# A change to a kernel

A Trainium2 kernel in Tile. Each change is traced through the code before it is run; then its result is given, and at the end why.

## The inputs

From the reference program:

~~~python
D_MODEL = 2048
BATCH = 1
SEQ = 1024
DEPTH = 1
N_MIXERS = 4
MIX_WIDTH = D_MODEL
RMS_EPS = 1e-6
NEG_INF = -1e30
S5_GROUP = 16
S5_GROUPS = MIX_WIDTH // S5_GROUP
S5_STATE = 64
S5_DT_MIN = 1e-3
S5_DT_MAX = 1e-1
DIFF_HEADS = 16
DIFF_HEAD_DIM = MIX_WIDTH // (2 * DIFF_HEADS)
Q_BLOCK = 128
MOBA_HEADS = 16
MOBA_HEAD_DIM = MIX_WIDTH // MOBA_HEADS
MOBA_BLOCK = 256
MOBA_TOPK = 3
MOBA_Q_CHUNK = 16
SWA_Q_HEADS = 32
SWA_KV_HEADS = 4
SWA_HEAD_DIM = MIX_WIDTH // SWA_Q_HEADS
SWA_WINDOW = 128
kernel_name = 'hybrid_s5_diff_moba_swa_trunk'
_drawn_inputs = setup_inputs
def setup_inputs(seed: int = 0) -> dict:
    key = jax.random.key(seed)
    ks = jax.random.split(key, 32)
    f32 = jnp.float32
    d, e = D_MODEL, MIX_WIDTH
    n_a, n_b, n_c, n_d = (_n_layers_of(0), _n_layers_of(1), _n_layers_of(2), _n_layers_of(3))
    g, p, c = S5_GROUPS, S5_STATE, S5_GROUP
    def nrm(k, shape, scale):
        return jax.random.normal(k, shape, f32) * scale
    swa_cols = SWA_Q_HEADS * SWA_HEAD_DIM + 2 * SWA_KV_HEADS * SWA_HEAD_DIM + e
    n_idx = jnp.arange(p, dtype=f32)
    return {
        'x': nrm(ks[0], (BATCH, SEQ, d), 1.0),
        'pre_norm': 1.0 + nrm(ks[1], (DEPTH, d), 0.02),
        'post_norm': 1.0 + nrm(ks[2], (DEPTH, d), 0.02),
        's5_w_in': nrm(ks[3], (n_a, d, 2 * e), d ** -0.5),
        's5_a_re': -0.5 + nrm(ks[4], (n_a, g, p), 0.01),
        's5_a_im': math.pi * n_idx + nrm(ks[5], (n_a, g, p), 0.01),
        's5_log_dt': jax.random.uniform(ks[6], (n_a, g), f32, math.log(S5_DT_MIN), math.log(S5_DT_MAX)),
        's5_b_re': nrm(ks[7], (n_a, g, p, c), (2 * c) ** -0.5),
        's5_b_im': nrm(ks[8], (n_a, g, p, c), (2 * c) ** -0.5),
        's5_c_re': nrm(ks[9], (n_a, g, c, p), 0.5),
        's5_c_im': nrm(ks[10], (n_a, g, c, p), 0.5),
        's5_d': nrm(ks[11], (n_a, e), 1.0),
        's5_w_glu': nrm(ks[12], (n_a, e, e), e ** -0.5),
        's5_b_glu': nrm(ks[13], (n_a, e), 0.01),
        's5_w_out': nrm(ks[14], (n_a, e, d), e ** -0.5),
        'diff_w_in': nrm(ks[15], (n_b, d, 4 * e), d ** -0.5),
        'diff_lq1': nrm(ks[16], (n_b, DIFF_HEAD_DIM), 0.1),
        'diff_lk1': nrm(ks[17], (n_b, DIFF_HEAD_DIM), 0.1),
        'diff_lq2': nrm(ks[18], (n_b, DIFF_HEAD_DIM), 0.1),
        'diff_lk2': nrm(ks[19], (n_b, DIFF_HEAD_DIM), 0.1),
        'diff_subln': 1.0 + nrm(ks[20], (n_b, 2 * DIFF_HEAD_DIM), 0.02),
        'diff_w_out': nrm(ks[21], (n_b, e, d), e ** -0.5),
        'moba_w_in': nrm(ks[22], (n_c, d, 4 * e), d ** -0.5),
        'moba_w_out': nrm(ks[23], (n_c, e, d), e ** -0.5),
        'swa_w_in': nrm(ks[24], (n_d, d, swa_cols), d ** -0.5),
        'swa_sinks': nrm(ks[25], (n_d, SWA_Q_HEADS), 0.5),
        'swa_w_out': nrm(ks[26], (n_d, e, d), e ** -0.5),
    }
def setup_inputs(seed=0):
    import zlib
    import numpy as np
    out = dict(_drawn_inputs(seed))
    spreads = {}
    factors = {'post_norm': 3.904, 's5_a_re': 8.0, 's5_b_glu': 8.0}
    for name, (base, spread) in spreads.items():
        noise = np.random.default_rng([zlib.crc32(name.encode()), seed]).standard_normal(out[name].shape)
        drawn = base * np.exp(spread * noise) if base else spread * noise
        out[name] = jnp.asarray(drawn.astype(out[name].dtype))
    for name, factor in factors.items():
        out[name] = (out[name] * factor).astype(out[name].dtype)
    return out
~~~

## The kernel

This version passes the check below. Parts that the changes do not touch are left out, as marked.

~~~python
import math
from collections import deque
from contextlib import ExitStack
import concourse.bass as bass
import concourse.tile as tile
from concourse import mybir
from concourse._compat import with_exitstack
F32 = mybir.dt.float32
F32R = mybir.dt.float32r
I32 = mybir.dt.int32
AF = mybir.ActivationFunctionType
OP = mybir.AluOpType
AX = mybir.AxisListType
EPS = 1e-6
NS = 8
NK = 128
GC = 16
# ... lines 18 to 33 left out
    op(v.tensor_scalar, r, n, -0.693359375, None, op0=OP.mult)
    op(v.tensor_tensor, r, r, xc, op=OP.add)
    op(v.tensor_scalar, p, n, 2.12194440e-4, None, op0=OP.mult)
    op(v.tensor_tensor, r, r, p, op=OP.add)
    _poly(op, v, p, r, [1.9875691500e-4, 1.3981999507e-3, 8.3334519073e-3, 4.1665795894e-2,
                        1.6666665459e-1, 5.0000001201e-1])
    op(v.tensor_tensor, p, p, r, op=OP.mult)
    op(v.tensor_tensor, p, p, r, op=OP.mult)
    op(v.tensor_tensor, p, p, r, op=OP.add)
    op(v.tensor_scalar, p, p, 1.0, None, op0=OP.add)
    op(v.tensor_scalar, e, n, 127.0, 2.0 ** 23, op0=OP.add, op1=OP.mult)
    op(v.tensor_tensor, out, p, e.bitcast(F32), op=OP.mult)
def _rsqrt(nc, pool, dst, var, tag, n=1, k=1.0, meanwhile=None):
    v = nc.vector
    r = pool.tile([128, n], F32, name=tag + "_r")
    t = pool.tile([128, n], F32, name=tag + "_t")
    nc.scalar.activation(r, var, AF.Sqrt)
    if meanwhile is not None:
        meanwhile()
    v.reciprocal(r, r)
    v.tensor_tensor(t, r, r, op=OP.mult)
    v.tensor_tensor(t, t, var, op=OP.mult)
    v.tensor_scalar(t, t, -0.5 * k, 1.5 * k, op0=OP.mult, op1=OP.add)
    v.tensor_tensor(dst, r, t, op=OP.mult)
@with_exitstack
def s5_trunk_kernel(ctx: ExitStack, tc: tile.TileContext, x, pre_norm, post_norm, w_in, a_re, a_im,
                    log_dt, b_re, b_im, c_re, c_im, d_skip, w_glu, b_glu, w_out, out):
    nc = tc.nc
    v, act, pe = nc.vector, nc.scalar, nc.tensor
    D = x.shape[2]
    KT = D // 128
    G = D // GC
    HB = G // 4
    E2 = 2 * D
    x, out = x[0], out[0]
    w_in, w_glu, w_out = w_in[0], w_glu[0], w_out[0]
    consts = ctx.enter_context(tc.tile_pool(name="consts", bufs=1))
    actp = ctx.enter_context(tc.tile_pool(name="acts", bufs=4 * KT))
    wp = ctx.enter_context(tc.tile_pool(name="weights", bufs=3))
    ev = ctx.enter_context(tc.tile_pool(name="evac", bufs=3))
    ps = ctx.enter_context(tc.tile_pool(name="psum", bufs=4, space=bass.MemoryType.PSUM))
    dram = ctx.enter_context(tc.tile_pool(name="scratch", bufs=1, space=bass.MemoryType.DRAM))
# ... lines 76 to 95 stand in the diff
                       ap=[[n, GC], [GC * n, 8], [1, 512]])
    def load_piece(i, ahead=False):
# ... lines 98 to 119 stand in the diff
            hv = h.rearrange("p (j c g) -> p j c g", j=4, c=GC)
            lv = l.rearrange("p (j c g) -> p j c g", j=4, c=GC)
        act.activation(hv, rv, AF.Copy)
        v.tensor_tensor(lv, rv, hv.bitcast(F32), op=OP.subtract)
        hi_t[i], lo_t[i] = h, l
    ident = consts.tile([128, 128], F32)
    kio = consts.tile([128, 128], F32)
    cmask = consts.tile([128, GC], F32)
    sgn = consts.tile([128, 1], F32)
    hpi = consts.tile([128, 1], F32)
    nc.gpsimd.iota(kio, pattern=[[1, 128]], base=0, channel_multiplier=-1,
                   allow_small_or_imprecise_dtypes=True)
    v.tensor_scalar(ident, kio, 0.0, None, op0=OP.is_equal)
    nc.gpsimd.iota(kio, pattern=[[1, 128]], base=0, channel_multiplier=0,
                   allow_small_or_imprecise_dtypes=True)
    v.tensor_tensor(cmask, ident[:, 0:16], ident[:, 32:48], op=OP.add)
    v.tensor_tensor(cmask, cmask, ident[:, 64:80], op=OP.add)
    v.tensor_tensor(cmask, cmask, ident[:, 96:112], op=OP.add)
    v.memset(sgn[0:64], 1.0)
    v.memset(sgn[64:128], -1.0)
    v.memset(hpi, math.pi / 2)
    gain = consts.tile([128, KT], F32)
    bhalf = consts.tile([128, KT], F32)
    dcol = consts.tile([128, HB], F32)
    tab2 = consts.tile([128, 3, G // 2], F32)
    tab_d = dram.tile([128, HB, 264], F32, name="tab_d")
    pw_d = dram.tile([8, G, 2, NP], F32, name="pw_d")
    bb_d = dram.tile([GC, G, 2, NP], F32, name="bb_d")
# ... lines 148 to 153 stand in the diff
    NQ = KT // 4
    p0 = ExitStack()
    keep = p0.enter_context(tc.tile_pool(name="keep", bufs=1))
    p0s = ExitStack()
    sm = p0s.enter_context(tc.tile_pool(name="small", bufs=1))
    ldt = sm.tile([G, 1], F32, name="ldt")
    lr = sm.tile([G, NP], F32, name="lr")
    li = sm.tile([G, NP], F32, name="li")
    gtmp = sm.tile([2 * KT, 128], F32, name="gtmp")
    dtmp = sm.tile([HB, 4, 32], F32, name="dtmp")
    rstd = sm.tile([128, NS], F32, name="rstd")
    var = sm.tile([128, NS], F32, name="var")
    ssq = sm.tile([128, NS, NQ], F32, name="ssq")
    act.activation(rstd[:, 0:1], hpi, AF.Sqrt)
    nc.gpsimd.dma_start(gtmp[:KT], pre_norm[0].rearrange("(k p) -> k p", p=128))
    nc.gpsimd.dma_start(gtmp[KT:], b_glu[0].rearrange("(k p) -> k p", p=128))
    v.memset(dtmp, 0.0)
    nc.gpsimd.dma_start(dtmp[:, :, :GC], d_skip[0].rearrange("(h j c) -> h j c", j=4, c=GC))
    hT = {}
    dg = {}
    xa = {}
    for s in range(4):
        for c in range(NQ):
            t = actp.tile([128, 512], F32, name="act")
            nc.sync.dma_start(t, xk[s][:, c * 512:(c + 1) * 512])
            xa[s, c] = t
    load_piece(0)
    for t, src in ((ldt, log_dt.rearrange("a g -> g a")), (lr, a_re[0]), (li, a_im[0])):
        nc.sync.dma_start(t, src)
    load_piece(1)
    load_piece(2)
    load_piece(3)
    for half in range(2):
        for kt in range(KT):
            hT[kt, half] = (actp.tile([128, 512], F32R, name="act"), actp.tile([128, 512], F32R, name="act"))
    p0x = ExitStack()
    xp = p0x.enter_context(tc.tile_pool(name="xload", bufs=4))
    def load_x(s):
        t = xp.tile([128, D], F32, name="x_t")
        nc.sync.dma_start(t, xk[s])
        for c in range(NQ):
            xa[s, c] = t[:, c * 512:(c + 1) * 512]
    sqa = ev.tile([128, 512], F32, name="ev_t", bufs=2)
    sqv = ev.tile([128, 512], F32, name="ev")
    dga = ev.tile([128, 512], F32, name="ev")
    def sq_x(s, c):
        if c % 2 == 0:
            act.activation(sqa, xa[s, c], AF.Square, accum_out=ssq[:, s, c:c + 1])
        else:
            v.scalar_tensor_tensor(sqv, xa[s, c], 1.0, xa[s, c], op0=OP.mult, op1=OP.mult,
                                   accum_out=ssq[:, s, c:c + 1])
    def rstd_x(s0, n):
        c = slice(s0, s0 + n)
        v.tensor_reduce(var[:, c], ssq[:, c], axis=AX.X, op=OP.add)
        v.tensor_scalar(var[:, c], var[:, c], 1.0 / D, EPS, op0=OP.mult, op1=OP.add)
        _rsqrt(nc, sm, rstd[:, c], var[:, c], "xr%d" % n, n)
# ... lines 210 to 212 left out
    def scale_x(s, c):
        if (s + c) % 2 == 0:
            act.activation(xa[s, c], xa[s, c], AF.Copy, scale=rstd[:, s:s + 1])
        else:
            v.tensor_scalar(xa[s, c], xa[s, c], rstd[:, s:s + 1], None, op0=OP.mult)
    def trans_x(half, kt, bk=None, js=(0, 1, 2, 3)):
        if kt >= KT:
            return
        pb = bank("s") if bk is None else bk
        c, o = divmod(kt * 128, 512)
        for j in js:
            po, xi = pb[:, j * 128:(j + 1) * 128], xa[4 * half + j, c][:, o:o + 128]
            if half == 0:
# ... lines 226 to 228 left out
        if js[-1] < 3:
            return pb
        h, l = hT[kt, half]
        act.activation(h, pb, AF.Copy, scale=gain[:, kt:kt + 1])
        v.scalar_tensor_tensor(l, pb, gain[:, kt:kt + 1], h.bitcast(F32), op0=OP.mult, op1=OP.subtract)
    ops = deque()
    def chain(lst):
        def op(f, *a, **k):
            lst.append(lambda: f(*a, **k))
        return op
    gp = nc.gpsimd
    def small(name):
        return sm.tile([G, NP], F32, name=name)
    def merge(a, b):
        while a or b:
            for q in (a, b):
                if q:
                    ops.append(q.popleft())
    op = chain(ops)
    den, t4 = small("den"), small("t4")
    op(gp.tensor_tensor, den, lr, lr, op=OP.mult)
    op(gp.tensor_tensor, t4, li, li, op=OP.mult)
    op(gp.tensor_tensor, den, den, t4, op=OP.add)
# ... lines 252 to 254 left out
    op(gp.tensor_scalar, th, li, dt, None, op0=OP.mult)
    op(gp.tensor_scalar, lrdt, lr, dt, None, op0=OP.mult)
    qa, qb = deque(), deque()
# ... lines 258 to 263 left out
    op(gp.tensor_tensor, r_, r_, th, op=OP.add)
    for c in (-4.837512969970703125e-4, -7.54978995489188e-8):
        op(gp.tensor_scalar, z_, n_, c, None, op0=OP.mult)
        op(gp.tensor_tensor, r_, r_, z_, op=OP.add)
    op(gp.tensor_tensor, z_, r_, r_, op=OP.mult)
    sn, cs = small("sn"), keep.tile([G, NP], F32, name="cs")
    _poly(op, gp, sn, z_, [-1.9515295891e-4, 8.3321608736e-3, -1.6666654611e-1])
    op(gp.tensor_tensor, sn, sn, z_, op=OP.mult)
    op(gp.tensor_tensor, sn, sn, r_, op=OP.mult)
    op(gp.tensor_tensor, sn, sn, r_, op=OP.add)
# ... lines 274 to 276 left out
    op(gp.tensor_tensor, cs, cs, z_, op=OP.mult)
    op(gp.tensor_scalar, cs, cs, -0.5, None, op0=OP.add)
    op(gp.tensor_tensor, cs, cs, z_, op=OP.mult)
    op(gp.tensor_scalar, cs, cs, 1.0, None, op0=OP.add)
    op = chain(qb)
    m_, am, cq, sq_ = small("m_"), small("am"), small("cq"), keep.tile([G, NP], F32, name="sq_")
    op(gp.tensor_scalar, m_, n_, 0.25, MAGIC, op0=OP.mult, op1=OP.add)
    op(gp.tensor_scalar, m_, m_, -MAGIC, None, op0=OP.add)
    op(gp.tensor_scalar, m_, m_, -4.0, None, op0=OP.mult)
    op(gp.tensor_tensor, m_, m_, n_, op=OP.add)
    op(gp.tensor_scalar, am, m_, 0.0, 2.0, op0=OP.is_gt, op1=OP.mult)
    op(gp.tensor_scalar, am, am, -1.0, None, op0=OP.add)
    op(gp.tensor_tensor, am, am, m_, op=OP.mult)
    op(gp.tensor_scalar, cq, am, -1.0, 1.0, op0=OP.mult, op1=OP.add)
    op(gp.tensor_scalar, sq_, am, -1.0, 2.0, op0=OP.mult, op1=OP.add)
    op(gp.tensor_tensor, sq_, sq_, m_, op=OP.mult)
# ... lines 293 to 303 left out
    op(gp.tensor_tensor, ta[:, 0], ta[:, 0], tb[:, 0], op=OP.subtract)
# ... lines 305 to 310 left out
    op(gp.tensor_tensor, t3, am1, lr, op=OP.mult)
    op(gp.tensor_tensor, t4, ab_i, li, op=OP.mult)
    op(gp.tensor_tensor, t3, t3, t4, op=OP.add)
    op(gp.tensor_tensor, t4, am1, li, op=OP.mult)
    op(gp.tensor_tensor, fr, t3, den, op=OP.mult)
    op(gp.tensor_tensor, t3, ab_i, lr, op=OP.mult)
    op(gp.tensor_tensor, t3, t3, t4, op=OP.subtract)
    op(gp.tensor_tensor, fi, t3, den, op=OP.mult)
    ch = keep.tile([G, 3, NP], F32, name="ch")
    tau = sn
    op(gp.tensor_tensor, am, mag, mag, op=OP.mult)
    op(gp.tensor_scalar, tau, r_, 4.0 / math.pi, None, op0=OP.mult)
    op(gp.tensor_tensor, am, am, am, op=OP.mult)
    op(gp.tensor_scalar, m_, tau, MAGIC, -MAGIC, op0=OP.add, op1=OP.add)
    op(gp.tensor_tensor, ch[:, 0], am, am, op=OP.mult)
    op(gp.tensor_tensor, tau, tau, m_, op=OP.subtract)
    op(gp.tensor_scalar, ch[:, 1], tau, 96.0, -96.0, op0=OP.add, op1=OP.add)
    op(gp.tensor_tensor, ch[:, 2], tau, ch[:, 1], op=OP.subtract)
# ... lines 329 to 331 left out
    for lo_, n in ((1, 1), (2, 2), (4, 4)):
        sa = slice(1, 1 + n)
        so = slice(1 + lo_, 1 + lo_ + n)
# ... lines 335 to 338 left out
        op(gp.tensor_tensor, pr[:, so], ta[:, :n], tb[:, :n], op=OP.subtract)
# ... lines 340 to 343 left out
    def params(n):
        for _ in range(n):
            if ops:
                ops.popleft()()
# ... lines 348 to 354 left out
    def vec_rest():
        pb = bank("s")
        pe.transpose(pb[:, :2 * KT], bperm, ident[:2 * KT, :2 * KT])
        v.tensor_scalar(bhalf, pb[:, KT:2 * KT], 0.5, None, op0=OP.mult)
# ... lines 359 to 362 left out
    def prep():
        while not x_done:
            yield
        p0x.close()
        p0s.close()
        p1 = ExitStack()
        big = p1.enter_context(tc.tile_pool(name="prep", bufs=1))
        craw = big.tile([G, GC, 2, NP], F32, name="tabA")
        brw = big.tile([G, 2, NP, GC], F32, name="tabB")
# ... lines 372 to 386 left out
        for f, p in enumerate((pr, pi)):
            po = pst[:, :, f].rearrange("p h g t -> p t h g")
            for t0 in range(0, 9, 4):
# ... lines 390 to 394 left out
                act.activation(po[:NP, t0:t0 + nt], pv, AF.Copy)
# ... lines 396 to 398 left out
        def transposed(src, st, scale):
            o = st.rearrange("p h g c -> p c h g")
            for c0 in range(0, GC, 4):
                pb = bank("s")
                for j in range(4):
                    pe.transpose(pb[:, j * G:(j + 1) * G], src(c0 + j), ident[:G, :G])
                pv = pb[:, :4 * G].rearrange("p (c h g) -> p c h g", c=4, g=4)
                act.activation(o[:, c0:c0 + 4], pv, AF.Copy, scale=scale)
                yield pv, slice(c0, c0 + 4)
        for _ in range(YA):
            yield
        st = big.tile([128, HB, 2, 4, GC], F32, name="st12")
# ... lines 411 to 416 left out
        bb = big.tile([G, GC, 2, NP], F32, name="tabA")
# ... lines 418 to 420 left out
        for c0 in (0, 8):
            sl = slice(c0, c0 + 8)
            for o, a, b, op in ((0, 0, 1, OP.subtract), (1, 1, 0, OP.add)):
                t1 = ev.tile([128, 512], F32, name="ev_t", bufs=2).rearrange("g (c p) -> g c p", c=8)[:G]
                t2 = ev.tile([128, 512], F32, name="ev").rearrange("g (c p) -> g c p", c=8)[:G]
# ... lines 426 to 431 left out
        st = big.tile([128, HB, 4, GC], F32, name="st3")
        for _ in range(YB):
            yield
        for _ in transposed(lambda c: bb[:, c].rearrange("g a p -> g (a p)"), st, 1.0):
            yield
        nc.gpsimd.dma_start(tab_d[:, :, 128:192], st.rearrange("p h g c -> p h (g c)"))
        zpad = ev.tile([128, 128], F32, name="ev_t", bufs=2)
# ... lines 439 to 441 left out
        p1.close()
        p0.close()
        yield
    s5s = ExitStack()
    s5 = None
    S_b = []
    def s5_begin():
        nonlocal s5
        s5 = s5s.enter_context(tc.tile_pool(name="s5", bufs=1))
        t = s5.tile([128, 4, NK], F32, name="S")
        v.memset(t, 0.0)
        S_b.append(t)
    C0 = math.sqrt(2.0 / math.pi)
    rot = [128, 2, 2, NK]
    def s5_steps(h):
        st = {}
        blk, o = divmod(h, 2)
        def tab():
            st["t"] = s5.tile([128, 264], F32, name="tab", bufs=2)
            nc.sync.dma_start(st["t"], tab_d[:, h])
        def tab_in():
# ... lines 463 to 466 left out
            nc.sync.dma_start(st["P"].rearrange("p g f n -> p (g f n)"),
                              bass.AP(tensor=a.tensor, offset=a.offset, ap=[[n, 8], [0, GC], [1, 512]]))
            a = bb_d[0, 4 * h]
            nc.sync.dma_start(st["B"].rearrange("p g f n -> p (g f n)"),
                              bass.AP(tensor=a.tensor, offset=a.offset, ap=[[0, 8], [n, GC], [1, 512]]))
        def out_coef(part):
            t = st["t"]
            def cf(i):
                return t[:, 192 + 36 * i:228 + 36 * i].rearrange("p (g t) -> p g t", g=4)[:, :, :, None] \
                    .to_broadcast([128, 4, 9, GC])
            def fld(f):
                return t[:, 64 * f:64 * f + 64].rearrange("p (g c) -> p g c", g=4)[:, :, None, :] \
                    .to_broadcast([128, 4, 9, GC])
            if part == 0:
                st["Q"] = s5.tile([128, 4, 9, GC], F32, name="Q", bufs=2)
                v.tensor_tensor(st["Q"], cf(0), fld(0), op=OP.mult)
            elif part == 1:
                st["tmp"] = s5.tile([128, 4, 9, GC], F32, name="otmp")
# ... lines 485 to 487 left out
        def in_coef(part):
# ... lines 489 to 493 left out
            elif part == 1:
                st["wb"] = s5.tile(shp, F32, name="rotsb")
                v.tensor_tensor(st["wb"], P[:, :, 1:2].to_broadcast(shp), B, op=OP.mult)
            else:
                W = st["W1"] = s5.tile([128, 4, 2, NP], F32, name="W1", bufs=2)
                v.tensor_tensor(W[:, :, 0], st["wa"][:, :, 0], st["wb"][:, :, 1], op=OP.subtract)
                v.tensor_tensor(W[:, :, 1], st["wa"][:, :, 1], st["wb"][:, :, 0], op=OP.add)
        def phase(i):
# ... lines 502 to 505 left out
            if i < 2:
# ... lines 507 to 510 left out
                v.scalar_tensor_tensor(w[:, i], kio, f1, m[:, i], op0=OP.mult, op1=OP.subtract)
# ... lines 512 to 515 left out
        def sincos():
            w, m = st["w"], st["m"]
            c = s5.tile([128, 2, NK], F32, name="cos", bufs=2)
            s = s5.tile([128, 2, NK], F32, name="sin", bufs=2)
            act.activation(w, w, AF.Abs)
            act.activation(m, m, AF.Abs)
            act.activation(c, w, AF.Sin, bias=hpi, scale=-2.0 * math.pi)
            act.activation(s, m, AF.Sin, bias=hpi, scale=-2.0 * math.pi)
# ... lines 524 to 531 left out
        def evac():
            hs = st["hs"] = s5.tile([128, 128], F32, name="H")
            act.activation(hs[:, GC:], st["Hp"][:, GC:128], AF.Copy)
            v.scalar_tensor_tensor(hs[:, :GC], cmask, dcol[:, h:h + 1], st["Hp"][:, :GC], op0=OP.mult, op1=OP.add)
            hp = hp_d[h % NHP]
            nc.gpsimd.dma_start(hp[:, 1], hs)
            t = st["T"] = s5.tile([128, 4, 128], F32, name="T", bufs=2)
            for g in range(4):
                a = hp[32 * g:32 * g + GC].rearrange("c a b -> c (a b)")
                nc.gpsimd.dma_start(t[:, g], bass.AP(tensor=a.tensor, offset=a.offset + 16,
                                                     ap=[[16, 8], [256, 16], [1, 128]]))
        def load_u():
            st["U"] = s5.tile([128, 4, NK], F32, name="U", bufs=2)
# ... lines 545 to 554 left out
        def times(src, which):
            st["A" if which == "cb" else "B"] = s5.tile(rot, F32, name="rot" + which)
            v.tensor_tensor(st["A" if which == "cb" else "B"], st[src], st[which], op=OP.mult)
        def unrot():
            V = st["V"] = s5.tile(rot, F32, name="rotV")
            v.tensor_tensor(V[:, 0], st["A"][:, 0], st["B"][:, 1], op=OP.add)
            v.tensor_tensor(V[:, 1], st["A"][:, 1], st["B"][:, 0], op=OP.subtract)
        def scan():
            X = st["X"] = s5.tile(rot, F32, name="rotX")
            for i in range(2):
                r8 = tab2[:, 0, 2 * h + i:2 * h + i + 1].to_broadcast([128, NK])
                for hh in range(2):
                    v.tensor_tensor_scan(X[:, hh, i], r8, st["V"][:, hh, i], 0.0, op0=OP.mult, op1=OP.add)
        def state(par):
            S = S_b[0].rearrange("p (i a) k -> p a i k", a=2)
            n = NK - 1
            sl = slice(64 * par, 64 * par + 64)
            A, B = st["A"], st["B"]
            v.tensor_tensor(S[0:64, par, :, 1:], A[sl, 0, :, :n], B[sl, 1, :, :n], op=OP.subtract)
            v.tensor_tensor(S[64:128, par, :, 1:], A[sl, 1, :, :n], B[sl, 0, :, :n], op=OP.add)
# ... lines 575 to 581 left out
        def gelu(i):
            y = st["y"]
            if i == 0:
                t = st["gt"] = s5.tile([128, 512], F32, name="gel_t")
                act.activation(t, y, AF.Square)
                act.activation(t, t, AF.Copy, scale=C0 * 0.044715, bias=C0)
            elif i == 1:
                v.tensor_tensor(st["gt"], st["gt"], y, op=OP.mult)
            elif i == 2:
                act.activation(st["gt"], st["gt"], AF.Tanh)
            else:
                g = s5.tile([128, 512], F32, name="gel_g", bufs=2)
                v.scalar_tensor_tensor(g, st["gt"], 1.0, y, op0=OP.add, op1=OP.mult)
                nc.gpsimd.dma_start(g_d[blk].rearrange("s c g k -> (s c) g k")[:, 4 * o:4 * o + 4],
                                    g.rearrange("p (g k) -> p g k", g=4))
        return [(0, tab, ()), (1, tab_in, ()), (8, in_coef, (0,)), (9, in_coef, (1,)), (10, in_coef, (2,)),
                (12, phase, (0,)), (13, phase, (1,)), (14, phase, (2,)),
                (15, out_coef, (0,)), (16, out_coef, (1,)), (17, out_coef, (2,)), (18, sincos, ()),
                (22, build, ()), (26, evac, ()), (34, load_u, ()), (44, chunk_in, ()),
                (48, times, ("pv", "cb")), (49, times, ("pv", "sb")), (50, unrot, ()), (51, scan, ()),
                (52, times, ("X", "cb")), (53, times, ("X", "sb")), (54, state, (0,)), (55, state, (1,)),
                (62, output, ()), (65, gelu, (0,)), (67, gelu, (1,)), (68, gelu, (2,)), (70, gelu, (3,))]
    TICK = 26
    thunks = {}
    def at(slot, f, *a):
        thunks.setdefault(slot, []).append((f, a))
    def plan(start):
        at(start, s5_begin)
        for h in range(HB):
            for off, f, a in s5_steps(h):
                at(start + TICK * h + off, f, *a)
    slot = [0]
    bg = [prep()]
    def advance(n):
        for _ in range(n):
            if bg[0] is not None and slot[0] >= BG0:
                if next(bg[0], 0) == 0:
                    bg[0] = None
                    plan(slot[0] + 14)
            for f, a in thunks.pop(slot[0], []):
                f(*a)
            slot[0] += 1
    def flush():
        while bg[0] is not None or thunks:
            advance(1)
    BG0, YA, YB = KT, 6, 7
    PI = [0]
    LA, SA = 4, 2
    def begin_piece():
        i = PI[0]
        PI[0] += 1
        load_piece(i + LA)
# ... lines 634 to 650 stand in the diff
        if t < KT:
            o = ev.tile([128, 4, NK], F32, name="ev")
            act.activation(o[:, ::-1], p.rearrange("p (s k) -> p s k", s=4), AF.Copy)
            dst = u_d[t].rearrange("s c g k -> (c g) s k")[:, 4 * (1 - h):4 * (1 - h) + 4]
            nc.sync.dma_start(dst, o)
        elif i == 0:
            w = evw[h] = ev.tile([128, 512], F32, name="ev_t", bufs=2)
            act.activation(w, p, AF.Tanh, scale=0.5)
        else:
            o = ev.tile([128, 512], F32, name="ev")
            v.scalar_tensor_tensor(o, evw[h], 1.0, p, op0=OP.add, op1=OP.mult)
            (nc.sync if t < 2 * KT - 2 else nc.gpsimd).dma_start(z_d[t - KT][h], o)
    for s in range(2):
        for c in range(NQ):
            sq_x(s, c)
    rstd_x(0, 2)
    diag_x(0)
    diag_x(1)
    vec_gain()
    NE = min(7, KT)
    pp0 = {0: bank("d")}
    first = [trans_x(0, k, None if k < 4 else bank("d"), (0, 1)) for k in range(NE)]
    for s in (2, 3):
        for c in range(NQ):
            sq_x(s, c)
        rstd_x(s, 1)
        diag_x(s)
        if s == 3:
            split_piece(0)
        for k in range(NE):
            trans_x(0, k, first[k], (s,))
    split_piece(1)
    v.tensor_copy(bperm.rearrange("k (c g) -> k c g", c=GC), gtmp.rearrange("k (g c) -> k c g", c=GC))
    hooks = {}
    def hook(ui, kt, f, *a):
        hooks.setdefault((ui, kt), []).append((f, a))
    for i in range(4 * NQ):
        hook(0, i * KT // (4 * NQ), sq_x, 4 + i // NQ, i % NQ)
    params(3)
    hook(0, 4, inv_den)
    hook(0, 4, params, len(ops))
    hook(1, 2, vec_rest)
    hook(1, 0, rstd_x, 4, 4)
    for i in range(4 * NQ):
        hook(1, 1 + i * 5 * KT // (8 * 4 * NQ), scale_x, 4 + i % 4, i // 4)
    for k in range(4):
        hook(1, KT - 4 + k, trans_x, 1, k)
    xload = {0: (4,), 1: (5,), 2: (6,), 3: (7,)} if KT == 16 else {0: (4, 5, 6, 7)}
    for ui, (t, halves) in enumerate(units):
        pp = {h: bank("d") for h in halves} if ui else pp0
        lastz = ui == len(units) - 1
        for k0 in range(0, KT, 4):
            i = PI[0]
            wh, wl = begin_piece()
            for s in xload.get(i, ()):
                load_x(s)
            for j in range(4):
                kt = k0 + j
                js = slice(j * 128, (j + 1) * 128)
                tg = [(pp[h], hT[kt, h][0], hT[kt, h][1]) for h in halves]
                for o, xh, xl in tg:
                    pe.matmul(o, lhsT=wh[:, js], rhs=xh, start=kt == 0, stop=False)
                for o, xh, xl in tg:
                    pe.matmul(o, lhsT=wh[:, js], rhs=xl, start=False, stop=False)
                for o, xh, xl in tg:
                    pe.matmul(o, lhsT=wl[:, js], rhs=xh, start=False, stop=kt == KT - 1)
                if ui == 0:
                    trans_x(0, kt + NE)
                if ui == 2:
                    trans_x(1, kt + 4)
                for f, a in hooks.get((ui, kt), ()):
                    f(*a)
                if ui == 2 and kt == KT - 1:
                    x_done.append(1)
                advance(len(halves))
                for _ in range(len(halves)):
# ... lines 727 to 733 stand in the diff
        if KT < 16 or lastz:
            while pending:
                evac_unit(*pending.popleft()[1])
        if ui == len(units) - 2:
# ... lines 738 to 900 stand in the diff
    import numpy as np
    import concourse.bacc as bacc
    from concourse.bass_utils import run_bass_kernel_spmd
    nc = bacc.Bacc("TRN2", target_bir_lowering=False, num_devices=1)
    arrays, args = {}, []
    for name in _INS:
        a = np.ascontiguousarray(inputs[name])
        arrays[f"in_{name}_dram"] = a
        args.append(nc.dram_tensor(f"in_{name}_dram", a.shape, mybir.dt.from_np(a.dtype), kind="ExternalInput").ap())
    shape = tuple(inputs['x'].shape)
    args.append(nc.dram_tensor("out_0_dram", shape, F32, kind="ExternalOutput").ap())
    with tile.TileContext(nc) as tc:
        s5_trunk_kernel(tc, *args)
    r = run_bass_kernel_spmd(nc, [arrays], core_ids=[0])
    return r.results[0]["out_0_dram"]
~~~

## The check

Each version is built for the chip and then run in the instruction-level simulator with its race detector on. The run must end, and the outputs must be finite and agree with the reference within bounds. A version can fail by a data race, a semaphore race, a deadlock, NaN or inf, wrong values, a read of memory that it has not written, or a refusal by the build. The simulator fills memory that was never written with NaN and refuses most reads of bytes that still belong to an earlier tile. Tile gives a tile its slot at its first write; tiles of one tag take their slots in the order in which the code first writes them, while other ready work may be reordered; a deadlock over slots is found when the kernel is built.

## Change 1, to the kernel above

~~~diff
--- before.py
+++ after.py
@@ -76,20 +76,27 @@
     ctx.enter_context(tc.manual_schedule())
     def bank(tag):
         return ps.tile([128, 512], F32, tag=tag, name="ps_" + tag)
+    assert KT == 16
+    KH = KT // 2
+    TERMS = {1: ((0, 0), (1, 1), OP.add), 2: ((0, 0),), 3: ((0, 1), (1, 1), OP.subtract),
+             4: ((1, 0), (0, 0), OP.subtract), 5: ((1, 1),), 6: ((0, 0), (0, 1), OP.add),
+             7: ((1, 0), (1, 1), OP.add)}
+    PRODUCTS = (3, 6, 1, 5, 2, 4, 7)
     pieces = []
     units = [(0, (0,)), (1, (0,)), (0, (1,)), (1, (1,))] + [(t, (0, 1)) for t in range(2, 2 * KT)]
     for t, _ in units:
         for k0 in range(0, KT, 4):
             pieces.append(("in", t, k0))
-    for half in range(2):
-        for n in range(D // 512):
-            for kt in range(KT):
-                pieces.append(("glu", n, kt))
-        for n in range(D // 512):
-            for kt in range(KT):
-                pieces.append(("out", n, kt))
-    last = len(pieces) - KT
+    for n in range(KT // 2):
+        for k0 in range(0, KT, 2):
+            pieces.append(("glu", n, k0))
+    for m in PRODUCTS:
+        for nb in range(2):
+            for kt in range(KH):
+                pieces.append(("out", m, (nb, kt)))
+    last = len(pieces) - KH
     raw_t, hi_t, lo_t = {}, {}, {}
+    late = {}
     def rows_cg(w, kt, c0):
         n = w.shape[1]
         return bass.AP(tensor=w.tensor, offset=w.offset + kt * 128 * n + c0,
@@ -98,22 +105,34 @@
         if i >= len(pieces) or i >= last and not ahead:
             return
         kind, a, b = pieces[i]
-        r = wp.tile([128, 512], F32, name="w_raw", bufs=4) if i < last else ev.tile([128, 512], F32, name="ev")
-        raw_t[i] = r
+        if kind == "out":
+            nb, kt = b
+            raw_t[i] = []
+            for j, (kh, nh) in enumerate(TERMS[a][:2]):
+                r = (wp if j == 0 else late["wq"]).tile([128, 512], F32, name="w_raw" if j == 0 else "w_rb", bufs=4)
+                nc.sync.dma_start(r, rows_cg(w_out, KH * kh + kt, 1024 * nh + 512 * nb))
+                raw_t[i].append(r)
+            return
+        r = wp.tile([128, 512], F32, name="w_raw", bufs=4)
+        raw_t[i] = [r]
         if kind == "in":
             src = w_in[b * 128:(b + 4) * 128, a * 128:(a + 1) * 128].rearrange("(k p) n -> p k n", p=128)
             nc.sync.dma_start(r.rearrange("p (k n) -> p k n", k=4), src)
         else:
-            nc.sync.dma_start(r, rows_cg(w_glu if kind == "glu" else w_out, b, a * 512))
+            src = w_glu[b * 128:(b + 2) * 128, a * 256:(a + 1) * 256].rearrange("(k p) n -> p k n", p=128)
+            nc.sync.dma_start(r.rearrange("p (k n) -> p k n", k=2), src)
     def split_piece(i):
         if i >= len(pieces) or i not in raw_t:
             return
-        r = raw_t.pop(i)
+        r, *more = raw_t.pop(i)
+        kind, a, _ = pieces[i]
+        if more:
+            nc.gpsimd.tensor_tensor(r, r, more[0], op=TERMS[a][2])
         if i >= last:
             h, l = actp.tile([128, 512], F32R, name="act"), actp.tile([128, 512], F32R, name="act")
         else:
             h, l = wp.tile([128, 512], F32R, name="w_hi"), wp.tile([128, 512], F32R, name="w_lo")
-        if pieces[i][0] == "out":
+        if kind == "out":
             rv, hv, lv = r, h, l
         else:
             rv = r.rearrange("p (j g c) -> p j c g", j=4, c=GC)
@@ -148,6 +167,8 @@
     u_d = [dram.tile([NS, GC, 8, NK], F32, name=f"u_d{t}") for t in range(KT)]
     g_d = [dram.tile([NS, GC, 8, NK], F32, name=f"g_d{t}") for t in range(KT)]
     z_d = [dram.tile([2, 128, 512], F32, name=f"z_d{t}") for t in range(KT)]
+    y_d = [[dram.tile([128, 512], F32, name=f"y_d{h}_{k}") for k in range(KH)] for h in range(2)]
+    s_d = {m: [dram.tile([128, 512], F32, name=f"s_d{m}_{k}") for k in range(KH)] for m in (1, 2, 4, 5, 6, 7)}
     NHP = 3
     hp_d = [dram.tile([128, 2, 128], F32, name=f"hp_d{i}") for i in range(NHP)]
     xk = x.rearrange("(k s) d -> s k d", s=NS)
@@ -634,17 +655,26 @@
         split_piece(i + SA)
         return hi_t.pop(i), lo_t.pop(i)
     gact = {}
-    def load_g(half, kt, pool=ev):
-        r = pool.tile([128, 512], F32, name="ev")
-        q = nc.sync if half == 0 else nc.gpsimd
-        q.dma_start(r.rearrange("p (s k) -> p s k", s=4),
-                    g_d[kt].rearrange("s c g k -> (c g) s k")[:, 4 * half:4 * half + 4])
-        return r
-    def split_g(half, kt, r):
-        h, l = actp.tile([128, 512], F32R, name="act"), actp.tile([128, 512], F32R, name="act")
+    to_fetch = deque((kt, half) for kt in range(KT) for half in range(2))
+    fetched = deque()
+    def fetch_g():
+        if to_fetch:
+            kt, half = to_fetch.popleft()
+            r = act2.tile([128, 512], F32, name="act2")
+            nc.sync.dma_start(r.rearrange("p (s k) -> p s k", s=4),
+                              g_d[kt].rearrange("s c g k -> (c g) s k")[:, 4 * half:4 * half + 4])
+            fetched.append((kt, half, r))
+    def split(r, pool=None, name="act"):
+        pool = pool or actp
+        h, l = pool.tile([128, 512], F32R, name=name), pool.tile([128, 512], F32R, name=name)
         act.activation(h, r, AF.Copy)
         v.tensor_tensor(l, r, h.bitcast(F32), op=OP.subtract)
-        gact[kt, half] = (h, l)
+        return h, l
+    def next_g():
+        if fetched:
+            kt, half, r = fetched.popleft()
+            gact[kt, half] = split(r)
+            fetch_g()
     pending = deque()
     evw = {}
     def evac_unit(t, h, p, i):
@@ -727,7 +757,7 @@
                     if pending and pending[0][0] <= slot[0]:
                         evac_unit(*pending.popleft()[1])
                 if lastz:
-                    split_g(0, kt, graw[kt])
+                    next_g()
         for i in range(1 if t < KT else 2):
             for h in pp:
                 pending.append((slot[0] + 4 + 2 * i, (t, h, pp[h], i)))
@@ -738,163 +768,245 @@
             flush()
             s5s.close()
             fin = ctx.enter_context(tc.tile_pool(name="fin", bufs=1))
-            pgain = fin.tile([128, D], F32, name="pgain")
-            nc.gpsimd.dma_start(pgain, bass.AP(tensor=post_norm.tensor, offset=post_norm.offset, ap=[[0, 128], [1, D]]))
-            gp = ExitStack()
-            gpool = gp.enter_context(tc.tile_pool(name="graw", bufs=KT))
-            graw = [load_g(0, kt, gpool) for kt in range(KT)]
-    gp.close()
-    NC = D // 512
+            act2 = ctx.enter_context(tc.tile_pool(name="act2", bufs=KT))
+            late["wq"] = ctx.enter_context(tc.tile_pool(name="wq", bufs=4))
+            for _ in range(KT):
+                fetch_g()
     ok = out.rearrange("(k s) d -> s k d", s=NS)
     front, back = deque(), deque()
     groups = [0]
-    def step(kt):
+    def step():
         if front:
             front.popleft()()
-        elif back:
+        if back:
             back.popleft()()
-    def ahead(n, load, use):
+    def ahead(n, load, use, lag=2):
         got = {}
         def item(i):
             if i < n:
                 got[i] = load(i)
-            if i >= 2:
-                use(i - 2, got.pop(i - 2))
-        for i in range(n + 2):
+            if i >= lag:
+                use(i - lag, got.pop(i - lag))
+        for i in range(n + lag):
             back.append(lambda i=i: item(i))
     def banks():
         groups[0] += 1
         return [bank("ds"[groups[0] % 2]) for _ in range(4)]
-    def load_z(half, m, zt):
-        zt[m] = fin.tile([128, 512], F32, name="zl", bufs=2)
-        nc.gpsimd.dma_start(zt[m], z_d[m][half])
-    def glu_evac(half, m, p, yact, zt):
-        st = []
-        def gate():
-            z = zt[m]
-            q = ev.tile([128, 512], F32, name="ev_t", bufs=2)
-            st.append(q)
+    def store(dst, t):
+        nc.gpsimd.dma_start(dst, t)
+    def fetch(src):
+        r = ev.tile([128, 512], F32, name="ev")
+        nc.sync.dma_start(r, src)
+        return r
+    S = {3: {}}
+    def glu_evac(m, pp):
+        k = m % KH
+        st = {}
+        def gate(h):
+            z = fin.tile([128, 512], F32, name="zl", bufs=2)
+            nc.gpsimd.dma_start(z, z_d[m][h])
+            q = st[h] = ev.tile([128, 512], F32, name="ev_t", bufs=2)
+            act.activation(q, pp[h], AF.Tanh, scale=0.25, bias=bhalf[:, m:m + 1])
+            st["z"] = z
+        def mix(h):
+            q, z = st[h], st["z"]
             f = fin.tile([128, 512], F32, name="gf")
-            act.activation(q, p, AF.Tanh, scale=0.25, bias=bhalf[:, m:m + 1])
-            gh, gl = gact[m, half]
+            gh, gl = gact[m, h]
             v.tensor_tensor(f, gh.bitcast(F32), gl.bitcast(F32), op=OP.add)
             v.scalar_tensor_tensor(q, q, 1.0, z, op0=OP.add, op1=OP.mult)
-            if m % 4 < 2:
-                load_z(half, m + 2, zt)
             v.tensor_tensor(q, q, f, op=OP.mult)
-        def split():
-            q = st[0]
-            h, l = actp.tile([128, 512], F32R, name="act"), actp.tile([128, 512], F32R, name="act")
-            act.activation(h, q, AF.Copy)
-            v.tensor_tensor(l, q, h.bitcast(F32), op=OP.subtract)
-            yact[m] = (h, l)
-        return [gate, split]
-    def out_evac(n, s, p, Y, ysum):
-        cs_ = slice(n * 512, (n + 1) * 512)
+            if m < KH and h == 0:
+                S[3][k] = split(q, act2, "act2")
+        def first():
+            store(y_d[0][k], st[0])
+            store(y_d[1][k], st[1])
+            v.tensor_tensor(st[0], st[1], st[0], op=OP.subtract)
+        def first_out():
+            store(s_d[6][k], st[0])
+        def recall():
+            st["r"] = [fetch(y_d[h][k]) for h in range(2)]
+        def second():
+            store(s_d[4][k], st[1])
+            r0, r1 = st["r"]
+            t = st["t"] = ev.tile([128, 512], F32, name="ev")
+            v.tensor_tensor(t, r0, st[1], op=OP.add)
+            v.tensor_tensor(r0, r0, st[0], op=OP.add)
+            v.tensor_tensor(r1, r1, st[1], op=OP.add)
+            v.tensor_tensor(st[0], st[0], st[1], op=OP.subtract)
+        def second_out():
+            store(s_d[1][k], st["t"])
+            store(s_d[5][k], st["r"][0])
+            store(s_d[2][k], st["r"][1])
+            store(s_d[7][k], st[0])
+        steps = [lambda: gate(0), lambda: mix(0), lambda: gate(1), lambda: mix(1)]
+        return steps + ([first, first_out] if m < KH else [recall, second, second_out])
+    for n in range(KT // 2):
+        pp = banks()
+        for k0 in range(0, KT, 2):
+            wh, wl = begin_piece()
+            for i in range(2):
+                kt = k0 + i
+                for j in range(2):
+                    js = slice((2 * i + j) * 128, (2 * i + j + 1) * 128)
+                    tg = [(pp[2 * j + half], *gact[kt, half]) for half in range(2)]
+                    for o, gh, gl in tg:
+                        pe.matmul(o, lhsT=wh[:, js], rhs=gh, start=kt == 0, stop=False)
+                    for o, gh, gl in tg:
+                        pe.matmul(o, lhsT=wh[:, js], rhs=gl, start=False, stop=False)
+                    for o, gh, gl in tg:
+                        pe.matmul(o, lhsT=wl[:, js], rhs=gh, start=False, stop=kt == KT - 1)
+                for _ in range(2):
+                    next_g()
+                step()
+        for j in range(2):
+            front.extend(glu_evac(2 * n + j, pp[2 * j:2 * j + 2]))
+    Y = {}
+    ysum = [fin.tile([128, 4, 4], F32, name=f"ysum{h}") for h in range(2)]
+    yr = [fin.tile([128, 4], F32, name=f"yr{h}") for h in range(2)]
+    pgain = []
+    def y_tile(h, s, n):
+        if (h, s, n) not in Y:
+            Y[h, s, n] = actp.tile([128, 512], F32, name="act")
+        return Y[h, s, n]
+    def final(h, s, n):
         j = ev.tile([128, 512], F32, name="ev_t", bufs=2)
-        act.activation(j, p, AF.Square, accum_out=ysum[:, s, n:n + 1])
-        v.tensor_tensor(Y[:, s, cs_], p, pgain[:, cs_], op=OP.mult)
-    def out_scale(ysum, yr):
+        act.activation(j, Y[h, s, n], AF.Square, accum_out=ysum[h][:, s, n:n + 1])
+        gained.append((h, s, n))
+    gained = deque()
+    def gain_next():
+        if gained and pgain:
+            h, s, n = gained.popleft()
+            nc.gpsimd.tensor_tensor(Y[h, s, n], Y[h, s, n], pgain[n], op=OP.mult)
+    def out_evac(m, nb, s, p):
+        lo, hi = nb, 2 + nb
+        if m == 3:
+            act.activation(y_tile(0, s, hi), p, AF.Copy)
+        elif m == 6:
+            v.tensor_tensor(y_tile(1, s, hi), p, Y[0, s, hi], op=OP.add)
+        elif m == 1:
+            act.activation(y_tile(0, s, lo), p, AF.Copy)
+            v.tensor_tensor(Y[1, s, hi], p, Y[1, s, hi], op=OP.add)
+        elif m == 5:
+            v.tensor_tensor(Y[0, s, lo], Y[0, s, lo], p, op=OP.subtract)
+            v.tensor_tensor(Y[0, s, hi], p, Y[0, s, hi], op=OP.add)
+            final(0, s, hi)
+        elif m == 2:
+            act.activation(y_tile(1, s, lo), p, AF.Copy)
+            v.tensor_tensor(Y[1, s, hi], Y[1, s, hi], p, op=OP.subtract)
+            final(1, s, hi)
+        elif m == 4:
+            v.tensor_tensor(Y[0, s, lo], p, Y[0, s, lo], op=OP.add)
+            v.tensor_tensor(Y[1, s, lo], p, Y[1, s, lo], op=OP.add)
+            final(1, s, lo)
+        else:
+            v.tensor_tensor(Y[0, s, lo], p, Y[0, s, lo], op=OP.add)
+            final(0, s, lo)
+    def out_scale(h):
         yv = fin.tile([128, 4], F32, name="yv")
-        v.tensor_reduce(yv, ysum, axis=AX.X, op=OP.add)
+        v.tensor_reduce(yv, ysum[h], axis=AX.X, op=OP.add)
         v.tensor_scalar(yv, yv, 1.0 / (64.0 * D), EPS, op0=OP.mult, op1=OP.add)
-        _rsqrt(nc, fin, yr, yv, "yr", 4, 0.125)
-    def last_part(s, ysum):
-        yv = fin.tile([128, 1], F32, name="yp", bufs=2)
-        v.tensor_reduce(yv, ysum[:, s, :NC - 1], axis=AX.X, op=OP.add)
-        v.tensor_scalar(yv, yv, 1.0 / (64.0 * D), EPS, op0=OP.mult, op1=OP.add)
-        return yv
-    def last_scale(n, s, p, Y, ysum, yr, yv):
-        j = ev.tile([128, 512], F32, name="ev_t", bufs=2)
-        act.activation(j, p, AF.Square, accum_out=ysum[:, s, n:n + 1])
-        v.scalar_tensor_tensor(yv, ysum[:, s, n:n + 1], 1.0 / (64.0 * D), yv, op0=OP.mult, op1=OP.add)
-        cs_ = slice(n * 512, (n + 1) * 512)
-        _rsqrt(nc, fin, yr[:, s:s + 1], yv, "yl", 1, 0.125,
-               lambda: v.tensor_tensor(Y[:, s, cs_], p, pgain[:, cs_], op=OP.mult))
-    def out_x(half, s, n):
-        xr = ev.tile([128, 512], F32, name="ev") if n % 2 or half == 0 else fin.tile([128, 512], F32, name="zl", bufs=2)
-        (nc.gpsimd if half == 0 else nc.sync).dma_start(xr, xk[4 * half + s][:, n * 512:(n + 1) * 512])
+        _rsqrt(nc, fin, yr[h], yv, "yr", 4, 0.125)
+    def out_x(h, s, n, pool):
+        xr = ev.tile([128, 512], F32, name="ev") if pool is ev else pool.tile([128, 512], F32, name="act")
+        nc.sync.dma_start(xr, xk[4 * h + s][:, n * 512:(n + 1) * 512])
         return xr
-    def out_final(half, s, n, Y, yr, xr):
-        cs_ = slice(n * 512, (n + 1) * 512)
-        v.scalar_tensor_tensor(Y[:, s, cs_], Y[:, s, cs_], yr[:, s:s + 1], xr, op0=OP.mult, op1=OP.add)
-        (nc.gpsimd if half == 0 else act).dma_start(ok[4 * half + s][:, cs_], Y[:, s, cs_])
-    for half in range(2):
-        yact = {}
-        for n in range(NC):
+    def out_add(h, s, n, xr):
+        v.scalar_tensor_tensor(Y[h, s, n], Y[h, s, n], yr[h][:, s:s + 1], xr, op0=OP.mult, op1=OP.add)
+    def out_store(h, s, n, q):
+        q.dma_start(ok[4 * h + s][:, n * 512:(n + 1) * 512], Y[h, s, n])
+    def load_gain():
+        for n in range(4):
+            g = actp.tile([128, 512], F32, name="act")
+            nc.gpsimd.dma_start(g, bass.AP(tensor=post_norm.tensor, offset=post_norm.offset + 512 * n,
+                                           ap=[[0, 128], [1, 512]]))
+            pgain.append(g)
+    def second_half(i, xr):
+        s, n = i // 4, i % 4
+        while any(g[0] == 1 and g[1] == s for g in gained):
+            gain_next()
+        out_add(1, s, n, xr)
+        if i > 0:
+            out_store(1, (i - 1) // 4, (i - 1) % 4, nc.gpsimd)
+    xs = {}
+    for q, m in enumerate(PRODUCTS):
+        if q + 1 < len(PRODUCTS):
+            nm = PRODUCTS[q + 1]
+            S[nm] = {}
+            def get(kt, nm=nm):
+                pool, name = (act2, "act2") if nm in (5, 7) else (actp, "act")
+                h, l = pool.tile([128, 512], F32R, name=name), pool.tile([128, 512], F32R, name=name)
+                nc.sync.dma_start(l.bitcast(F32), s_d[nm][kt])
+                return h, l
+            def use(kt, hl, nm=nm):
+                h, l = hl
+                act.activation(h, l.bitcast(F32), AF.Copy)
+                v.tensor_tensor(l, l.bitcast(F32), h.bitcast(F32), op=OP.subtract)
+                S[nm][kt] = hl
+            ahead(KH, get, use)
+        if m == 4:
+            load_gain()
+        if m == 7:
+            front.append(lambda: out_scale(1))
+            ahead(16, lambda i: out_x(1, i // 4, i % 4, ev), second_half)
+            back.append(lambda: out_store(1, 3, 3, nc.gpsimd))
+        for nb in range(2):
             pp = banks()
-            zt = {}
-            for kt in range(KT):
+            if m == 7 and nb == 1:
+                break
+            for kt in range(KH):
                 wh, wl = begin_piece()
-                gh, gl = gact[kt, half]
-                for j in range(4):
-                    js = slice(j * 128, (j + 1) * 128)
-                    pe.matmul(pp[j], lhsT=wh[:, js], rhs=gh, start=kt == 0, stop=False)
-                    pe.matmul(pp[j], lhsT=wh[:, js], rhs=gl, start=False, stop=False)
-                    pe.matmul(pp[j], lhsT=wl[:, js], rhs=gh, start=False, stop=kt == KT - 1)
-                step(kt)
-                if kt >= KT - 2:
-                    load_z(half, 4 * n + kt - (KT - 2), zt)
-            for j in range(4):
-                front.extend(glu_evac(half, 4 * n + j, pp[j], yact, zt))
-        if KT < 8:
-            while front:
-                front.popleft()()
-        if half == 0:
-            ahead(KT, lambda kt: load_g(1, kt), lambda kt, r: split_g(1, kt, r))
-        ysum = fin.tile([128, 4, NC], F32, name="ysum", bufs=2)
-        yr = fin.tile([128, 4], F32, name="yr", bufs=2)
-        if half == 0:
-            finY = ctx.enter_context(tc.tile_pool(name="finY", bufs=1))
-        Y = finY.tile([128, 4, D], F32, name="Y")
-        for n in range(NC):
-            pp = banks()
-            if half == 1 and n == NC - 1:
-                break
-            for kt in range(KT):
-                wh, wl = begin_piece()
-                yh, yl = yact[kt]
-                if half == 1 and n == NC - 2:
+                yh, yl = S[m][kt]
+                if m == 7:
                     load_piece(last + kt, True)
                     split_piece(last + kt - 2)
                 for s in range(4):
                     ss = slice(s * 128, (s + 1) * 128)
                     pe.matmul(pp[s], lhsT=yh[:, ss], rhs=wh, start=kt == 0, stop=False)
                     pe.matmul(pp[s], lhsT=yh[:, ss], rhs=wl, start=False, stop=False)
-                    pe.matmul(pp[s], lhsT=yl[:, ss], rhs=wh, start=False, stop=kt == KT - 1)
-                step(kt)
+                    pe.matmul(pp[s], lhsT=yl[:, ss], rhs=wh, start=False, stop=kt == KH - 1)
+                step()
+                if m == 4 or m == 7:
+                    gain_next()
             for s in range(4):
-                front.append(lambda n=n, s=s, p=pp[s], Y=Y, ys=ysum: out_evac(n, s, p, Y, ys))
-        if half == 0:
-            back.append(lambda ys=ysum, yr=yr: out_scale(ys, yr))
-            ahead(4 * NC, lambda i: out_x(0, i // NC, i % NC),
-                  lambda i, xr, Y=Y, yr=yr: out_final(0, i // NC, i % NC, Y, yr, xr))
-    n = NC - 1
+                front.append(lambda m=m, nb=nb, s=s, p=pp[s]: out_evac(m, nb, s, p))
     ws = []
     for s in range(4):
         ss = slice(s * 128, (s + 1) * 128)
-        xr = {}
-        for kt in range(KT):
+        for n in range(4):
+            xs[n] = out_x(0, s, n, actp)
+        for kt in range(KH):
             if s == 0:
-                if NC == 1:
-                    load_piece(last + kt, True)
-                split_piece(last + kt + min(2, KT - 1 - kt) if NC > 1 else last + kt)
+                split_piece(last + kt + min(2, KH - 1 - kt))
                 ws.append((hi_t.pop(last + kt), lo_t.pop(last + kt)))
             wh, wl = ws[kt]
-            yh, yl = yact[kt]
+            yh, yl = S[7][kt]
             pe.matmul(pp[s], lhsT=yh[:, ss], rhs=wh, start=kt == 0, stop=False)
             pe.matmul(pp[s], lhsT=yh[:, ss], rhs=wl, start=False, stop=False)
-            pe.matmul(pp[s], lhsT=yl[:, ss], rhs=wh, start=False, stop=kt == KT - 1)
-            step(kt)
-            if kt == KT // 2:
-                while front:
-                    front.popleft()()
-                for c in range(NC):
-                    xr[c] = out_x(1, s, c)
-                yv = last_part(s, ysum)
-        last_scale(n, s, pp[s], Y, ysum, yr, yv)
-        for c in range(NC):
-            out_final(1, s, c, Y, yr, xr[c])
+            pe.matmul(pp[s], lhsT=yl[:, ss], rhs=wh, start=False, stop=kt == KH - 1)
+            step()
+            gain_next()
+        if s == 0:
+            while front:
+                front.popleft()()
+        while any(g[0] == 0 and g[1] == s for g in gained):
+            gain_next()
+        yv = fin.tile([128, 1], F32, name="yp", bufs=2)
+        y1 = fin.tile([128, 1], F32, name="yq", bufs=2)
+        v.tensor_tensor(yv, ysum[0][:, s, 0:1], ysum[0][:, s, 2:3], op=OP.add)
+        v.tensor_tensor(yv, yv, ysum[0][:, s, 3:4], op=OP.add)
+        v.tensor_scalar(yv, yv, 1.0 / (64.0 * D), EPS, op0=OP.mult, op1=OP.add)
+        Ys = Y[0, s, 1]
+        v.tensor_tensor(Ys, pp[s], Ys, op=OP.add)
+        j = ev.tile([128, 512], F32, name="ev_t", bufs=2)
+        act.activation(j, Ys, AF.Square, accum_out=y1)
+        v.scalar_tensor_tensor(yv, y1, 1.0 / (64.0 * D), yv, op0=OP.mult, op1=OP.add)
+        _rsqrt(nc, fin, yr[0][:, s:s + 1], yv, "yl", 1, 0.125,
+               lambda: v.tensor_tensor(Ys, Ys, pgain[1], op=OP.mult))
+        for n in (0, 2, 3, 1):
+            out_add(0, s, n, xs[n])
+            out_store(0, s, n, act)
+    while back:
+        back.popleft()()
 _INS = ['x', 'pre_norm', 'post_norm', 's5_w_in', 's5_a_re', 's5_a_im', 's5_log_dt', 's5_b_re', 's5_b_im',
         's5_c_re', 's5_c_im', 's5_d', 's5_w_glu', 's5_b_glu', 's5_w_out']
 def kernel(**inputs):
~~~

### Trace

1. Hunks in diff order.
- Pieces and `TERMS`: the GLU runs once over both halves, and the out projection becomes seven products over 8-deep K.
- `load_piece`/`split_piece`: up to two raw tiles per out piece (`w_raw` and `w_rb`, 4 slots each), two being combined by a GpSimd `tensor_tensor`.
- DRAM: new `y_d` and `s_d`.
- g loads: `fetch_g`, `split`, `next_g`, with new tag `act2` (16 slots).
- Last input unit: calls `next_g`.
- Tail: `step` pops both `front` and `back`; `ahead` gains `lag=2`. New `glu_evac`, `out_evac`, gain, `out_scale`, `second_half` and a final column block, with `ysum[h]` and `yr[h]` in `fin`.

2. Is the algebra right? Write A11 and A21 for low k of halves 0 and 1, and A12 and A22 for high k. `first` stores A21-A11 in `s_d[6]`. `second` stores A22 (4), A11+A22 (1), A11+A12 (5), A21+A22 (2) and A12-A22 (7). S[3] is A11. Weights: 3 is B12-B22, 6 is B11+B12, 1 is B11+B22, 5 is B22, 2 is B11, 4 is B21-B11, 7 is B21+B22. Evacuation gives Y0hi = M3+M5, Y1hi = M6+M3+M1-M2, Y0lo = M1-M5+M4+M7 and Y1lo = M2+M4. These are the Strassen sums. Closed.

3. Are the DRAM spills written before they are read? For `m < KH`, `first` and `first_out` write `y_d` and `s_d[6]`. `recall` reads `y_d` only for m of 8 and up. `get` reads 6 in product 3. Products 1, 5, 2, 4 and 7 are read later, after `second_out` for m=15. That item is inside the 14 GLU items left over, popped in the 16 steps of product 3. The load of `s_d[1]` starts in product 6. Closed.

4. Slots of `act` (64).
- g: the last input unit makes 16 pairs' worth of `next_g` calls, 32 slots, while each kt frees four `hT` tiles. GLU n=0 makes the other 16 pairs by kt=7, before `gact[8, half]` is needed only at kt=8. Total 64.
- Out phase: product 6 holds S6 16, S1 16 and Y up to 16. Product 2 holds S2 16, S4 16, Y 24 and up to 4 more, which is 60. Product 7 holds Y 32, gain 4, final weights 16 and x 4, which is 56. All fit.
- `act2`: S3 (16) is released before S5 loads in product 1, and S5 before S7 loads in product 4. Closed.

5. Raw weights in product 7. At its start pieces last-6 and last-5 are held. kt=0: load last-4, split last-6, load last; three held. kt=1: load last-3, split last-5, load last+1; four held. kt=2: load last-2 wants a fifth slot. The next line, `split_piece(i + SA)`, splits last-4 and frees one. That split reads a tile loaded at kt=0 and needs no DMA queued behind the waiting load, so no cycle follows among the engines. The `w_rb` count is the same. At kt=3 the split of last-3 frees the slot for last-1 in the same way.

6. PSUM banks. `front` holds 14 items after GLU n=7. Product 3 nb=0 leaves 6+4=10, and nb=1 leaves 2+4=6. Product 6 nb=0 reuses the tag of product 3 nb=0, whose s=2 and s=3 evacuations come at its steps 0 and 1. The PE waits there, but those evacuations need only finished matmuls and a free Y slot. From the end of product 6 nb=0 onward, exactly 4 evacuations stand at every group boundary. Closed.

7. Space. The old tail held `pgain` 8 KiB and `Y` 32 KiB. The new tail holds `act2` 32 KiB and `wq` 8 KiB. Small tiles change by tens of bytes. The total cannot be formed from the printed lines, and growth is small.

8. Engines. GpSimd operands are SBUF only: raw weights, and `Y` with `pgain`. PSUM is read by `act` and `v`, with at most one PSUM tensor input per Vector instruction, as the Trainium skill's PSUM page requires. Closed.

9. Who writes `yr[1]` before `out_add(1, ...)` reads it? The only writer is `out_scale(1)`, through `_rsqrt(nc, fin, yr[h], yv, "yr", 4, 0.125)`. At m=7 the code does `front.append(lambda: out_scale(1))`, behind the evacuations of product 4 nb=1. `back` receives `ahead(16, ..., second_half)` with the default lag 2.

10. Is `front` empty or `back` late at that point? By step 6, `front` is [e0, e1, e2, e3, out_scale]. `back` got 10 items during product 4 and 16 steps popped them, so it starts with item(0). The steps of product 7 nb=0 are:
- kt=0: e0; item(0) loads x 0.
- kt=1: e1; item(1) loads x 1.
- kt=2: e2; item(2) loads x 2, then `use(0, ...)`, which is `second_half(0)`.
- kt=3: e3; item(3), `second_half(1)`.
- kt=4: `out_scale(1)`; item(4), `second_half(2)`.

The old `elif back` drained `front` first, and the scale stood in `back` ahead of its users. The new `if back` removes that drain, and the scale now stands in `front`, its users in `back`.

11. Does anything in `second_half(0)` wait for the scale? Its loop `while any(g[0] == 1 and g[1] == s for g in gained)` only runs gains. `(1, 0, 0)` and `(1, 0, 1)` are already in `gained` or done, since e0 ran at kt=0. Then `out_add(1, 0, 0, xr)` runs `v.scalar_tensor_tensor(Y[h, s, n], Y[h, s, n], yr[h][:, s:s + 1], xr, ...)`. `yr[1]` has had no write and so has no slot. Dependencies follow the order of the code, so the later write cannot feed this read. `second_half(1)` does the same at kt=3. Only from kt=4 is the scalar written first.

12. The tail for half 0. `yr[0][:, s:s+1]` is written by `_rsqrt` just before the `out_add(0, ...)` calls of the same s. Columns 0, 2 and 3 of `ysum[0]` come from `final`; for n=0 the evacuations are popped by `step()` among s=0's matmuls, before `while front`. `Y[0, s, 1]` gets M7 and its square goes to `y1`. `pgain[1]` is loaded at m=4. Sound.

13. Weighing. Algebra, spills, slots and banks hold on the printed lines. The certain fault is the pair of reads of `yr[1]` at kt=2 and kt=3 of product 7, two steps and one step ahead of its only writer on every schedule. The forecast is a read of memory that was never written. A weaker alternative is that the same read shows up as a build stop because the tile has no slot, or as NaN.

Verdict before the run: it reads memory that it has not written, or goes out of bounds (chance of passing: 5 in 100).

### Result

The version deadlocked.

~~~text
DeadlockException: Deadlock detected!
Tile w_hi_11153 (needed by I-11155, InstActivation from kernel.py::141) is waiting for a slot of tag 'w_hi' (without tag= or offset=, a tile's tag is its name) of pool 'weights' (bufs=3); all of that tag's slots are held by w_hi_11062, w_hi_11092, w_hi_11126.
Tile ps_d_11120 (needed by I-11139, InstMatmult from kernel.py::964) is waiting for a slot of tag 'd' of pool 'psum' (bufs=4); all of that tag's slots are held by ps_d_10560, ps_d_11117, ps_d_11118, ps_d_11119.
Tile w_raw_11200 (needed by I-11201, InstDMACopy from kernel.py::113) is waiting for a slot of tag 'w_raw' (without tag= or offset=, a tile's tag is its name) of pool 'weights' (bufs=4); all of that tag's slots are held by w_raw_11087, w_raw_11121, w_raw_11148, w_raw_11175.
If the tiles on a line above must be live at the same time, raise bufs= for their tag or give some of them another tag.
  line 1024, in kernel: with tile.TileContext(nc) as tc:
~~~

## Trying a fix

The matmul at line 964 opens bank s=3 of product 3 nb=1; `ps_d_10560` is the fourth bank of GLU n=7, likewise tag `d`. Fourteen evacuation items remain after the GLU. Nb=0 pops eight, so item ten, `gate(1)` of m=15, which reads that bank, runs in `step()` of nb=1 kt=1. Before it, kt=1's `split_piece` puts `w_hi_11153` on ScalarE, needing a slot that kt=0's blocked matmuls free: a cycle. Change 1's `range(KH)` loop halved the steps. Product 6 nb=0 repeats it with product 3 nb=0's s=3 evacuation at kt=1. Reducing `front` to eight items before product 3 cures both; later groups start with four evacuations. Steps 9 to 11 also hold: `second_half(0)` must follow `out_scale(1)`, so two empty `back` items delay it without extra `ev` slots.

~~~diff
--- before.py
+++ after.py
@@ -862,4 +862,6 @@
             front.extend(glu_evac(2 * n + j, pp[2 * j:2 * j + 2]))
     Y = {}
+    while len(front) > KH:
+        front.popleft()()
     ysum = [fin.tile([128, 4, 4], F32, name=f"ysum{h}") for h in range(2)]
     yr = [fin.tile([128, 4], F32, name=f"yr{h}") for h in range(2)]
@@ -948,4 +950,5 @@
         if m == 7:
             front.append(lambda: out_scale(1))
+            back.extend([lambda: None] * 2)
             ahead(16, lambda i: out_x(1, i // 4, i % 4, ev), second_half)
             back.append(lambda: out_store(1, 3, 3, nc.gpsimd))
~~~

Six early pops leave eight items for product 3 nb=0, so every bank is evacuated one group before its tag returns. Both padding items put `second_half(0)` at kt=4, just after `out_scale(1)`; 21 `back` items fit the 40 remaining steps, and at most three `ev` tiles live. Peaks of `act` stay at 60 of 64. The remaining risks are the raw-weight slots in product 7, where a load waits for the split on the next line, and a hidden fault in the new tail. Chance of passing: 80 in 100.

The patched version gave wrong values.

~~~text
output 0 (1, 1024, 2048): relative error 3.597e-01 (under 2e-2 is asked for); farthest at (0, 24, 1845): 3.1276354789733887 for -7.075824737548828
~~~

### A second try, on top of the first

The first try's deadlock is gone and the run ends; the wrong values, relative error 3.597e-01, were hidden behind it. GLU matmuls contract over partitions. `fetch_g` loads activations from `g_d` as `(c g)`, so partition 8c+g holds feature 16g+c. The earlier weight load used `rows_cg`, whose first two steps, n and 16n, give weight rows that order. Change 1's `src = w_glu[...]` with `"(k p) n -> p k n"` leaves them natural, pairing activations with wrong weights and spoiling every gate. The column permutation in `split_piece` never touches rows. A repair must restore row order in both 128-row blocks. Reordering activations would misalign `mix` and `z_d`. Parameterising the width of `rows_cg` permits one 256-column DMA per block, keeping the change's packed piece; `w_out` loads already use it.

~~~diff
--- before.py
+++ after.py
@@ -98,8 +98,8 @@
     raw_t, hi_t, lo_t = {}, {}, {}
     late = {}
-    def rows_cg(w, kt, c0):
+    def rows_cg(w, kt, c0, nc_=512):
         n = w.shape[1]
         return bass.AP(tensor=w.tensor, offset=w.offset + kt * 128 * n + c0,
-                       ap=[[n, GC], [GC * n, 8], [1, 512]])
+                       ap=[[n, GC], [GC * n, 8], [1, nc_]])
     def load_piece(i, ahead=False):
         if i >= len(pieces) or i >= last and not ahead:
@@ -120,6 +120,6 @@
             nc.sync.dma_start(r.rearrange("p (k n) -> p k n", k=4), src)
         else:
-            src = w_glu[b * 128:(b + 2) * 128, a * 256:(a + 1) * 256].rearrange("(k p) n -> p k n", p=128)
-            nc.sync.dma_start(r.rearrange("p (k n) -> p k n", k=2), src)
+            for k in range(2):
+                nc.sync.dma_start(r[:, k * 256:(k + 1) * 256], rows_cg(w_glu, b + k, a * 256, 256))
     def split_piece(i):
         if i >= len(pieces) or i not in raw_t:
~~~

Each GLU matmul now contracts activation and weight rows in one `(c g)` order, while the columns keep the layout that `js` selects. The piece still fills one 512-column `w_raw` tile with the same slots, through two DMAs of the access pattern used before, now 256 wide. Space and queue order stay unchanged. The seven products and spills were recounted without another fault, so the remaining risk is an unseen wrong value or a race between the added DMAs. Chance of passing: 90 in 100.

The patched version passed the check.

The pass confirms the row order, the only thing changed between the last two runs. The pops and the two empty `back` items were first run together, so the `yr[1]` hunk is not proven alone. The patched version was not run on a chip. It cures the faults and keeps the packed pieces; six evacuation items lose their interleaving with product 3. "Peaks of `act` stay at 60 of 64" holds only for the out phase: the GLU fills all 64.

## Why change 1 failed

The rule that the engine keeps written order is read from `manual_schedule()` and the message: a slot is safe to wait for when nothing that frees it stands behind a blocked instruction. The old loops made sixteen calls of `step(kt)` per group, so the evacuations of one group were written before its tag returned.

The second fault's rule: the rows of both operands of a matmul must name the same features, since it sums over partitions. The old GLU load kept it through `rows_cg`.

On a chip. The build stops while the instructions are being ordered, so no program exists and nothing reaches a chip.

The trace in hindsight. Step 6 went wrong. It compared product 6 nb=0 with product 3 nb=0 and never paired product 3 nb=1 with GLU n=7, though its counts of 14 and 10 were right. Its claim that "those evacuations need only finished matmuls and a free Y slot" ignored the split written ahead of the evacuation on the same engine.

Steps 9 to 11 describe a genuine further fault, which no run showed, as the build stopped earlier. The patched version does not have it: `second_half(0)` now follows `out_scale(1)`. Step 13 wrongly ranked it as what the check would report, and its statement that the banks hold repeats the error of step 6.

No step checked the row order of the `w_glu` load against `g_d`. The first try's run gave wrong values, and mending that order alone made the check pass.

To carry over. When deferred evacuations share an engine with weight splits, find for each reuse of a PSUM tag the step that writes the last reader of the old bank. Here it must be written before the next `begin_piece()` after the first matmul that needs that bank, because three `w_hi` slots leave no more slack. When a weight load is rewritten, compare its row order with that of the activations.
